# A change to a kernel

A Trainium2 kernel in Tile for eight cores. Each change is traced through the code before it is run; then its result is given, and at the end why.

## The inputs

From the reference program:

~~~python
D_MODEL = 2048
BATCH = 1
SEQ = 256
DEPTH = 1
HEAD_DIM = 128
N_HEADS_FOX = 8
N_HEADS_DIL = 8
D_FOX = N_HEADS_FOX * HEAD_DIM
D_DIL = N_HEADS_DIL * HEAD_DIM
MIX_WIDTH = D_FOX + D_DIL
D_IN_PROJ = 3 * D_FOX + N_HEADS_FOX + 3 * D_DIL
D_FF = 256 * (-(-8 * D_MODEL // (3 * 256)))
PLE_DIM = 256
Q_BLOCK = 128
DILATED_PATTERNS = ((128, 1), (512, 4), (2048, 16))
N_REL_BUCKETS = 32
REL_MAX_DISTANCE = 2048
RMS_EPS = 1e-6
NEG_INF = -1e30
kernel_name = "hybrid_fox_dilated_macaron_block"
_drawn_inputs = setup_float32
def setup_float32(seed: int = 0) -> dict:
    key = jax.random.key(0)
    ks = jax.random.split(key, 24)
    nrm = lambda k, shape, s: jax.random.normal(k, shape, jnp.float32) * s
    gain = lambda k: 1.0 + 0.05 * jax.random.normal(k, (DEPTH, D_MODEL), jnp.float32)
    return {
        "x": nrm(ks[0], (BATCH, SEQ, D_MODEL), 1.0),
        "p": nrm(ks[1], (DEPTH, BATCH, SEQ, PLE_DIM), 1.0),
        "norm_ffn1": gain(ks[2]),
        "ffn1_w_gate": nrm(ks[3], (DEPTH, D_MODEL, D_FF), D_MODEL ** -0.5),
        "ffn1_w_up": nrm(ks[4], (DEPTH, D_MODEL, D_FF), D_MODEL ** -0.5),
        "ffn1_w_down": nrm(ks[5], (DEPTH, D_FF, D_MODEL), D_FF ** -0.5),
        "norm_mix": gain(ks[6]),
        "w_in": nrm(ks[7], (DEPTH, D_MODEL, D_IN_PROJ), D_MODEL ** -0.5),
        "b_f": 2.0 + nrm(ks[8], (DEPTH, N_HEADS_FOX), 0.1),
        "w_o": nrm(ks[9], (DEPTH, MIX_WIDTH, D_MODEL), MIX_WIDTH ** -0.5),
        "norm_ffn2": gain(ks[10]),
        "ffn2_w_gate": nrm(ks[11], (DEPTH, D_MODEL, D_FF), D_MODEL ** -0.5),
        "ffn2_w_up": nrm(ks[12], (DEPTH, D_MODEL, D_FF), D_MODEL ** -0.5),
        "ffn2_w_down": nrm(ks[13], (DEPTH, D_FF, D_MODEL), D_FF ** -0.5),
        "norm_ple": gain(ks[14]),
        "w_ple_gate": nrm(ks[15], (DEPTH, D_MODEL, D_MODEL), D_MODEL ** -0.5),
        "w_ple_proj": nrm(ks[16], (DEPTH, PLE_DIM, D_MODEL), PLE_DIM ** -0.5),
        "rel_table": nrm(ks[17], (N_REL_BUCKETS, N_HEADS_DIL), 0.5),
        "norm_final": 1.0 + 0.05 * jax.random.normal(ks[18], (D_MODEL,), jnp.float32),
    }
def setup_float32(seed=0):
    import zlib
    import numpy as np
    out = dict(_drawn_inputs(seed))
    spreads = {}
    factors = {'norm_ffn1': 2.674,
     'b_f': 24.752,
     'norm_ffn2': 3.314,
     'norm_ple': 52.91,
     'norm_mix': 6.443}
    for name, (base, spread) in spreads.items():
        noise = np.random.default_rng([zlib.crc32(name.encode()), seed]).standard_normal(out[name].shape)
        drawn = base * np.exp(spread * noise) if base else spread * noise
        out[name] = __import__('jax').numpy.asarray(drawn.astype(out[name].dtype))
    for name, factor in factors.items():
        out[name] = (out[name] * factor).astype(out[name].dtype)
    return out
def setup_inputs():
    return {k: jnp.asarray(v).astype(jnp.bfloat16) for k, v in setup_float32(0).items()}
~~~

## The kernel

This version passes the check below. Parts that the changes do not touch are left out, as marked.

~~~python
import math
import numpy as np
import concourse.bass as bass
from concourse import mybir
from concourse.libnrt import PhysicalAddress, get_dma_mask_from_physical, logical_to_physical_core_id
BF = mybir.dt.bfloat16
F32 = mybir.dt.float32
FH = mybir.dt.float16
HS = 1.0 / 16
ALU = mybir.AluOpType
ACTF = mybir.ActivationFunctionType
PE = mybir.EngineType.PE
POOL = mybir.EngineType.Pool
D, S, FF = 2048, 256, 704
# ... lines 15 to 18 left out
def input_shard_spec():
    col = (None, None, CORES)
    row = (None, CORES, None)
    return {
        "ffn1_w_gate": col, "ffn1_w_up": col, "ffn1_w_down": row,
        "ffn2_w_gate": col, "ffn2_w_up": col, "ffn2_w_down": row,
        "w_ple_gate": col, "w_ple_proj": col,
        "norm_mix": (None, CORES), "norm_ffn2": (None, CORES), "norm_ple": (None, CORES),
        "norm_final": (CORES,), "w_o": row,
    }
def _peers(arm):
    me = arm.logical % 8
    base = arm.logical - me
    ps = int(arm) % 128
    out = []
    for r in range(8):
        pd = logical_to_physical_core_id(base + r, arm.node_id_4, trn_type="TRN2")
        assert pd // 8 == ps // 8
        mask = sum(1 << e for e in ENGINES[(ps ^ pd) % 8])
        assert mask & ~get_dma_mask_from_physical(ps, pd) == 0
        out.append((r, PhysicalAddress.from_phys(pd), mask))
    return me, out
def _bucket(d):
    me, nb, mx = 16, 32, 2048
    dd = np.maximum(d, 1).astype(np.float32)
    large = me + (np.log(dd / np.float32(me)) / np.float32(math.log(mx / me)) * np.float32(nb - me)).astype(np.int32)
    large = np.minimum(large, nb - 1)
    return np.where(d < me, d, large)
def kernel(tc, ins, outs):
    nc = tc.nc
    pe, act, dve, pool_e, sp = nc.tensor, nc.scalar, nc.vector, nc.gpsimd, nc.sync
    out = outs[0]
    pid = sp.partition_id()
    u = np.arange(383) - 127
    dist = 128 - u
    oh = np.zeros((2, 32, 384), np.float32)
    for m in range(383):
        if dist[m] >= 0:
            oh[1, _bucket(np.array([dist[m]]))[0], m] = 1.0
    p_i, j_i = np.arange(128)[:, None], np.arange(256)[None, :]
    dd = 128 + p_i - j_i
    cnt = ((dd >= 0) & (dd <= 128)).astype(int) + ((dd >= 0) & (dd % 4 == 0)) + ((dd >= 0) & (dd % 16 == 0))
    lnc = np.where(cnt > 0, np.log(np.maximum(cnt, 1)), -1e30)
    causal = np.where(dd >= 0, 0.0, -1e30)
    k_i, q_i = np.arange(128)[:, None], np.arange(128)[None, :]
    tri = np.concatenate([-(k_i <= q_i).astype(np.float32), -np.ones((128, 128))], axis=1)
    import ml_dtypes
    base_d = nc.inline_tensor(np.stack([causal, lnc]).astype(np.float32), name="cbase")
    tri_d = nc.inline_tensor(np.stack([tri, 0 * tri]).astype(np.float16), name="ctri")
    oh_d = nc.inline_tensor(oh.astype(ml_dtypes.bfloat16), name="conehot")
    id_d = nc.inline_tensor(np.eye(128).astype(ml_dtypes.bfloat16), name="cident")
    from contextlib import ExitStack
# ... lines 71 to 77 stand in the diff
        DR = ctx.enter_context(tc.tile_pool(name="dr", bufs=1, space=bass.MemoryType.DRAM))
        def mm(shape=(128, 512), dt=F32):
            return MM.tile(list(shape), dt, name="mmt", tag="mm")
        def aux(shape=(128, 512), dt=F32):
            return AUX.tile(list(shape), dt, name="auxt", tag="aux")
        kind = pid // 4
        Sync = mybir.DependencyInfo(mybir.DependencyClass.Sync, mybir.DependencyReason.SCHED_ONLY)
        window = []
        def load(o, i, paced=0):
            d = sp.dma_start(out=o, in_=i)
# ... lines 88 to 93 stand in the diff
        xt = [xt2[:, h, :] for h in range(2)]
        load(xt[0], ins["x"][0, 0:128, :])
        g1r = P.tile([16, 128], BF, name="g1r")
        act.dma_start(out=g1r[:], in_=ins["norm_ffn1"][0, :].rearrange("(k p) -> k p", p=128))
        xT2 = P.tile([128, 2, 16, 128], BF, name="xT2", tag="xT")
        xT = [xT2[:, h, :, :] for h in range(2)]
        def gu_tile(n, c):
            wg, wu = ins[f"ffn{n}_w_gate"], ins[f"ffn{n}_w_up"]
            t = WGU.tile([128, 2, 2 * FF], BF, name="wgut", tag="wgu")
            if n == 1 and c == 0:
                for k in range(2):
                    rows = slice(k * 128, (k + 1) * 128)
                    load(t[:, k, 0:FF], wg[0, rows, :])
                    load(t[:, k, FF:2 * FF], wu[0, rows, :])
                return t
            rows = slice(c * 256, (c + 1) * 256)
            load(t[:, :, 0:FF], wg[0, rows, :].rearrange("(k p) f -> p k f", p=128), 2 * (n == 2))
            load(t[:, :, FF:2 * FF], wu[0, rows, :].rearrange("(k p) f -> p k f", p=128), 2 * (n == 2))
            return t
        def down_tiles(n):
# ... lines 114 to 120 stand in the diff
            return dn
        gu1 = [gu_tile(1, 0)]
        load(xt[1], ins["x"][0, 128:256, :])
        gu1 += [gu_tile(1, c) for c in range(1, 8)]
        tcol = P.tile([32, 2], BF, name="tcol")
        bft = P.tile([128, 2], BF, name="bft")
        ohs = P.tile([32, 384], BF, name="ohs")
        hsel = (pid % 4) * 2
        with nc.allow_non_contiguous_dma(reason="two columns"):
            load(tcol[:], ins["rel_table"][:, bass.ds(hsel, 2)])
            load(bft[:], ins["b_f"][0:1, bass.ds(hsel, 2)].to_broadcast([128, 2]))
        load(ohs[:], oh_d[bass.ds(kind, 1), :, :].rearrange("o p f -> (o p) f"))
        base = P.tile([128, 256], F32, name="base")
        load(base[:], base_d[bass.ds(kind, 1), :, :].rearrange("o p f -> (o p) f"))
        tris = P.tile([128, 256], FH, name="tris")
        load(tris[:], tri_d[bass.ds(kind, 1), :, :].rearrange("o p f -> (o p) f"))
        dn1 = down_tiles(1)
        xo = [P.tile([128, 256], BF, name=f"xo{h}") for h in range(2)]
        for h in range(2):
            load(xo[h][:], ins["x"][0, h * 128:(h + 1) * 128, bass.ds(pid * 256, 256)])
        gs = P.tile([128, 3, 2], BF, name="gs")
        for i, nme in enumerate(("norm_mix", "norm_ffn2", "norm_ple")):
            load(gs[:, i, :], ins[nme][0, :].rearrange("(k p) -> p k", p=128))
        win = [P.tile([128, 8, 776], BF, name=f"win{i}") for i in range(2)]
        shift = pid * 256 + kind * 2056
        for i in range(2):
# ... lines 147 to 153 stand in the diff
        idh = P.tile([128, 128], FH, name="idh")
        dve.tensor_copy(idh[:], idb[:])
        id2 = P.tile([128, 128], BF, name="id2")
        dve.tensor_scalar(id2[:], idb[:], 2.0 * HS, None, ALU.mult)
        zeros = P.tile([128, 512], BF, name="zeros")
        dve.memset(zeros[:], 0.0)
# ... lines 160 to 179 stand in the diff
                 for i, t in enumerate(agr_f)]
# ... lines 181 to 208 stand in the diff
                dve.tensor_copy(t[:], ps[:])
                rho[h] = t
            rho, inv, rho_later = {}, {}, {}
            def turn_x(h):
                for q in range(4):
                    ps = mm([128, 512], BF) if h == 0 else aux([128, 512], BF)
                    for k in range(4):
                        kt = q * 4 + k
                        pe.transpose(ps[:, k * 128:(k + 1) * 128], xt2[:, h, kt * 128:(kt + 1) * 128], idb[:])
                    dst, src = xT[h][:, q * 4:q * 4 + 4, :], ps[:].rearrange("p (k t) -> p k t", k=4)
                    if q == 1 and h == 0:
                        dve.tensor_copy(dst, src)
                    else:
                        act.copy(dst, src)
            def warm(n):
                ps = aux()
                for _ in range(n):
                    pe.matmul(ps[:], zeros[:, 0:128], zeros[:], start=True, stop=True)
            def stats_x(h):
                sq = W2.tile([128, D], BF, name="sqx", tag="snd")
# ... lines 229 to 237 stand in the diff
            def gu_alloc():
                return [mm(), mm(), mm()]
            cuts = [(0, 512), (512, 1024), (1024, 1408)]
            def gu_step(bk, src, gu, kt):
                for b, (lo, hi) in zip(bk, cuts):
                    w = gu[kt // 2][:, kt % 2, lo:hi]
                    pe.matmul(b[:, 0:hi - lo], src(kt), w.bitcast(FH) if gu is gu1 else w, start=kt == 0, stop=kt == 15)
            def ffn_act(bk, r):
                s = W2.tile([128, FF], F32, name="silu", tag="silu")
                hh = W2.tile([128, FF], FH, name="hh", tag="hh")
                act.activation(s[:, 0:512], bk[0][:, 0:512], ACTF.Silu, scale=r[:])
                act.activation(s[:, 512:704], bk[1][:, 0:192], ACTF.Silu, scale=r[:])
                rh = W2.tile([128, 1], F32, name="rhs", tag="rhs")
                dve.tensor_scalar(rh[:], r[:], HS, None, ALU.mult)
# ... lines 252 to 260 stand in the diff
                dve.tensor_copy(hT[:, 0:3, :], ps[:, 0:3, :])
# ... lines 262 to 313 stand in the diff
                return src
            def rstd_gathered(s, h):
                ss = P.tile([128, 1], F32, name=f"ss{s}{h}")
                dve.tensor_reduce(ss[:], agr[s, h][:, :, 128],
# ... lines 318 to 327 stand in the diff
            pe.transpose(psg[:], g1r[:], idb[0:16, 0:16])
            g1f = P.tile([128, 16], F32, name="g1f")
            dve.tensor_copy(g1f[:], psg[:])
            turn_x(0)
            bkA, bkB = gu_alloc(), gu_alloc()
            stepA = lambda kt: gu_step(bkA, lambda k: xT[0][:, k, :], gu1, kt)
            stepB = lambda kt: gu_step(bkB, lambda k: xT[1][:, k, :], gu1, kt)
            for kt in range(2):
                scaled(kt)
                stepA(kt)
            turn_x(1)
            for kt in range(2):
                stepB(kt)
            for kt in range(2, 10):
                scaled(kt)
                stepA(kt)
                stepB(kt)
            for kt in range(10, 16):
                scaled(kt)
                stepA(kt)
            stats_x(0)
            hA = ffn_act(bkA, rst[0, 0])
# ... lines 350 to 367 stand in the diff
            load(pt[:], ins["p"][0, 0].rearrange("(h p) f -> p h f", p=128))
# ... lines 369 to 406 stand in the diff
            qT, rt, rpair = {}, {}, {}
            qk_cols = [(0, 256), (128, 384)]
            def vf_alloc():
# ... lines 410 to 422 stand in the diff
                rp = P.tile([128, 2], FH, name=f"rp{h}")
                dve.scalar_tensor_tensor(z[:, 0, :], b[:, 256:258], r[:], bff[:], ALU.mult, ALU.add)
                dve.scalar_tensor_tensor(z[:, 1, :], z[:, 0, :], -1.0, z[:, 0, :], ALU.mult, ALU.min)
                act.activation(z[:, 2, :], z[:, 1, :], ACTF.Exp)
                act.activation(z[:, 2, :], z[:, 2, :], ACTF.Ln, bias=1.0)
                dve.tensor_copy(rp[:, 0:1], r[:])
                dve.tensor_tensor(out=rp[:, 1:2], in0=r[:], in1=rp[:, 0:1], op=ALU.subtract)
                v = P.tile([128, 2, 128], FH, name=f"v{h}")
                act.activation(v[:].rearrange("p a b -> p (a b)"), b[:, 0:256], ACTF.Copy, scale=r[:])
                dve.scalar_tensor_tensor(z[:, 3, :], z[:, 0, :], 0.0, z[:, 2, :], ALU.min, ALU.subtract)
                dve.tensor_copy(hl[:, 0:2], z[:, 3, :])
                dve.tensor_tensor(out=hl[:, 2:4], in0=z[:, 3, :], in1=hl[:, 0:2], op=ALU.subtract)
                lfb[h], vt[h], rpair[h] = hl, v, rp
            def attn_r(h):
                ps = aux([128, 128])
                for i in range(2):
                    pe.matmul(ps[:], rpair[h][:, i:i + 1].to_broadcast([128, 128]), idh[:], start=i == 0, stop=i == 1)
                t = P.tile([128, 128], F32, name=f"rt{h}")
                act.copy(t[:], ps[:])
                rt[h] = t
                qT[h] = P.tile([128, 2, 128], FH, name=f"qT{h}")
            def attn_qk(b, h, hd):
                dve.scalar_tensor_tensor(qT[h][:, hd, :], b[:, 0, :], SCALE, rt[h][:], ALU.mult, ALU.mult)
                dve.tensor_tensor(out=kT[:, hd, h * 128:(h + 1) * 128], in0=b[:, 1, :], in1=rt[h][:], op=ALU.mult)
            def attn_scores(h):
                nk = h + 1
                n = nk * 128
                sps = aux([128, 2, 256])
                for hd in range(2):
                    pe.matmul(sps[:, hd, 0:n], qT[h][:, hd, :], kT[:, hd, 0:n], start=True, stop=False)
                    for b in range(nk):
                        for part in range(2):
                            i = part * 2 + hd
                            pe.matmul(sps[:, hd, b * 128:n], lfb[b][:, i:i + 1].to_broadcast([128, 128]),
                                      tris[:, 0:n - b * 128], start=False, stop=b == nk - 1 and part == 1)
                sm = W2.tile([128, 2, 256], F32, name="sm", tag="silu")
                nm = W2.tile([128, 2], F32, name="nm", tag="nm")
                e = W2.tile([128, 2, 256], FH, name="e", tag="hh")
                den = W2.tile([128, 2], F32, name="den", tag="den")
                rd = W2.tile([128, 2], F32, name="rd", tag="rd")
                en = W2.tile([128, 2, 256], FH, name="en", tag="en")
                for hd in range(2):
                    dve.tensor_tensor(out=sm[:, hd, 0:n], in0=sps[:, hd, 0:n], in1=bias[:, hd, 256 - n:256], op=ALU.add)
                    dve.tensor_reduce(nm[:, hd:hd + 1], sm[:, hd, 0:n], mybir.AxisListType.X, ALU.max, negate=True)
                    act.activation(e[:, hd, 0:n], sm[:, hd, 0:n], ACTF.Exp, bias=nm[:, hd:hd + 1],
                                   accum_out=den[:, hd:hd + 1])
                for hd in range(2):
                    dve.reciprocal(rd[:, hd:hd + 1], den[:, hd:hd + 1])
                    dve.tensor_scalar(en[:, hd, 0:n], e[:, hd, 0:n], rd[:, hd:hd + 1], None, ALU.mult)
                return en
            def attn_pT(h, en):
                nk = h + 1
                ps = aux([128, 4, 128], FH)
                for hd in range(2):
                    for b in range(nk):
                        pe.transpose(ps[:, hd * nk + b, :], en[:, hd, b * 128:(b + 1) * 128], idh[:])
                t = W2.tile([128, 4, 128], FH, name="pT", tag="pT")
                dve.tensor_copy(t[:, 0:nk, :], ps[:, 0:nk, :])
                act.copy(t[:, nk:2 * nk, :], ps[:, nk:2 * nk, :])
                return t
            def attn_pv(h, t):
                nk = h + 1
                ps = aux([128, 2, 128])
                for hd in range(2):
                    for b in range(nk):
                        pe.matmul(ps[:, hd, :], vt[b][:, hd, :], t[:, hd * nk + b, :], start=b == 0, stop=b == nk - 1)
                oT = W2.tile([128, 2, 128], FH, name="oT", tag="oT")
                dve.tensor_copy(oT[:, 0, :], ps[:, 0, :])
# ... lines 491 to 547 stand in the diff
            hA = ffn_act(bkA, rA)
            rB = rstd_gathered(1, 1)
            bkB = gu_alloc()
# ... lines 551 to 572 stand in the diff
                for k in range(2):
                    pe.transpose(ps[:, 2 * h + k, :], pt[:, h, k * 128:(k + 1) * 128], idb[:])
            dve.tensor_copy(pT[:].rearrange("p a b c -> p (a b) c"), ps[:])
            projh = {}
            for h in range(2):
                ps = aux([128, 256])
                for k in range(2):
                    pe.matmul(ps[:], pT[:, h, k, :], wpp[:, k, :], start=k == 0, stop=k == 1)
                projh[h] = P.tile([128, 256], F32, name=f"projh{h}")
                act.mul(projh[h][:], ps[:], 0.5)
            def x3_tokens(h):
                xb = W2.tile([128, 2, 128], BF, name="xb", tag="xb")
                pool_e.tensor_copy(xb[:], xres[2, h][:])
                ps = mm([128, 256])
                for k in range(2):
                    pe.matmul(ps[:, k * 128:(k + 1) * 128], xb[:, k, :], idb[:], start=True, stop=True)
# ... lines 589 to 626 stand in the diff
~~~

## The check

Each version is built for the chip and then run in the instruction-level simulator with its race detector on. The run must end, and the outputs must be finite and agree with the reference within bounds. A version can fail by a data race, a semaphore race, a deadlock, NaN or inf, wrong values, a read of memory that it has not written, or a refusal by the build. The simulator fills memory that was never written with NaN and refuses most reads of bytes that still belong to an earlier tile. Tile gives a tile its slot at its first write; tiles of one tag take their slots in the order in which the code first writes them, while other ready work may be reordered; a deadlock over slots is found when the kernel is built. The race detector takes semaphore waits and drains, with what follows from them, as order. Queue order serves between TensorE's matmuls and transposes, except in the row-tile case below; on another engine it does not order a compute instruction's write after an earlier compute instruction's read, whatever the distance. It also counts as data races, when nothing orders them, two engines on one PSUM bank and 32-partition quadrant, reads included; two matmuls from different row tiles of one tiling mode into one bank and quadrant; and two Pool instructions in which different Q7 cores both read or both write the same 16 partitions, the cores being counted from each operand's start partition. A wait on an engine's compute instruction covers its earlier compute instructions. Most reads of SBUF or PSUM bytes last written under another tensor's name are refused, padding included.

## Change 1, to the kernel above

~~~diff
--- before.py
+++ after.py
@@ -71,7 +71,7 @@
     with ExitStack() as ctx:
         P = ctx.enter_context(tc.sbuf_pool(name="persist", bufs=1))
         WGU = ctx.enter_context(tc.sbuf_pool(name="wgu", bufs=8))
-        WD = ctx.enter_context(tc.sbuf_pool(name="wd", bufs=6))
+        WD = ctx.enter_context(tc.sbuf_pool(name="wd", bufs=5))
         W2 = ctx.enter_context(tc.sbuf_pool(name="work", bufs=2))
         MM = ctx.enter_context(tc.psum_pool(name="mm", bufs=6))
         AUX = ctx.enter_context(tc.psum_pool(name="aux", bufs=2))
@@ -88,6 +88,12 @@
             if paced:
                 tc.add_manual_dep(d.ins, window[-paced].ins.name, Sync, reason="leave the DMA engines to the exchanges")
             window.append(d)
+        wd5 = [P.tile([128, D], BF, name=f"wd5{n}") for n in range(2)]
+        for t in wd5:
+            pool_e.memset(t[64:128, :], 0.0)
+        hTs = [P.tile([128, 6, 128], FH, name=f"hT{h}") for h in range(2)]
+        for h in range(2):
+            pool_e.memset(hTs[h][64:128, 5, :], 0.0)
         idb = P.tile([128, 128], BF, name="idb")
         act.dma_start(out=idb[:], in_=id_d[:, :])
         xt2 = P.tile([128, 2, D], BF, name="xt2", tag="xw")
@@ -114,7 +120,7 @@
             wdn = ins[f"ffn{n}_w_down"]
             dn = []
             for c in range(6):
-                t = WD.tile([128, D], BF, name="wdt", tag="wd")
+                t = WD.tile([128, D], BF, name="wdt", tag="wd") if c < 5 else wd5[n - 1]
                 n_r = 128 if c < 5 else 64
                 load(t[0:n_r, :], wdn[0, c * 128:c * 128 + n_r, :], 2 * (n == 2))
                 dn.append(t)
@@ -147,7 +153,7 @@
             rows = slice(i * 1024, (i + 1) * 1024)
             for c in range(3):
                 load(win[i][:, :, c * 256:(c + 1) * 256],
-                     ins["w_in"][0, rows, bass.ds(shift + c * 1024, 256)].rearrange("(k p) f -> p k f", p=128), 3)
+                     ins["w_in"][0, rows, bass.ds(shift + c * 1024, 256)].rearrange("(k p) f -> p k f", p=128), 2)
             with nc.allow_non_contiguous_dma(reason="two columns"):
                 load(win[i][:, :, 768:770],
                      ins["w_in"][0, rows, bass.ds(hsel + 3072, 2)].rearrange("(k p) f -> p k f", p=128))
@@ -160,20 +166,26 @@
         ones = P.tile([128, 1], BF, name="ones")
         dve.memset(ones[:], 1.0)
         rst = {}
-        def rstd_of(ss, name):
+        def rstd_of(ss, name, eng=pool_e):
             xh = P.tile([128, 2], F32, name=name + "x")
             r = P.tile([128, 1], F32, name=name)
             dve.tensor_scalar(xh[:, 0:1], ss, 1.0 / D, EPS, ALU.mult, ALU.add)
             I32 = mybir.dt.int32
             dve.tensor_scalar(r[:].bitcast(I32), xh[:, 0:1].bitcast(I32), 1, None, ALU.logical_shift_right)
-            dve.tensor_scalar(xh[:, 1:2], xh[:, 0:1], 0.5, None, ALU.mult)
-            dve.tensor_scalar(r[:].bitcast(I32), r[:].bitcast(I32), -1, 0x5F3759DF - (1 << 31), ALU.mult, ALU.add)
+            pool = eng is pool_e
+            dve.tensor_scalar(xh[:, 1:2], xh[:, 0:1], -0.5 if pool else 0.5, None, ALU.mult)
+            dve.tensor_scalar(r[:].bitcast(I32), r[:].bitcast(I32), -1, 0x5F3759DF - (0 if pool else 1 << 31), ALU.mult, ALU.add)
             for _ in range(3):
-                dve.scalar_tensor_tensor(xh[:, 0:1], r[:], xh[:, 1:2], r[:], ALU.mult, ALU.mult)
-                dve.scalar_tensor_tensor(r[:], xh[:, 0:1], 1.5, r[:], ALU.subtract, ALU.mult)
+                if pool:
+                    eng.tensor_tensor(out=xh[:, 0:1], in0=r[:], in1=r[:], op=ALU.mult)
+                    eng.tensor_scalar(xh[:, 0:1], xh[:, 0:1], xh[:, 1:2], 1.5, ALU.mult, ALU.add)
+                    eng.tensor_tensor(out=r[:], in0=r[:], in1=xh[:, 0:1], op=ALU.mult)
+                else:
+                    eng.scalar_tensor_tensor(xh[:, 0:1], r[:], xh[:, 1:2], r[:], ALU.mult, ALU.mult)
+                    eng.scalar_tensor_tensor(r[:], xh[:, 0:1], 1.5, r[:], ALU.subtract, ALU.mult)
             return r
         ag_sem = {}
-        n_ex = 14
+        n_ex = 64
         a2a_b = [P.tile([128, 8, 256], FH, name=f"a2a{h}") for h in range(2)]
         agr_f = [P.tile([128, 8, 129], F32, name=f"agr{h}") for h in range(4)]
         agr_b = [t[:].rearrange("p r c -> p (r c)").bitcast(FH if i < 2 else BF).rearrange("p (r c) -> p r c", r=8)
@@ -181,28 +193,35 @@
         a2a = {(s, h): a2a_b[h] for s in range(3) for h in range(2)}
         agr = {(s, h): agr_f[h] for s in range(3) for h in range(2)}
         fin = agr_f[2:]
+        for t in fin:
+            pool_e.memset(t[:], 0.0)
         shared = [t[:] for t in a2a_b + agr_f]
         with tc.collective(replica_groups=[list(range(8))], shared_outs=shared, sems=n_ex) as cc, \
-                tc.manual_schedule(engines={PE, mybir.EngineType.Activation, mybir.EngineType.DVE, mybir.EngineType.SP}):
+                tc.manual_schedule(engines={PE, mybir.EngineType.Activation, mybir.EngineType.DVE, mybir.EngineType.SP, POOL}):
             slot = iter(range(n_ex))
-            def exchange(dst, src_of):
-                sem = cc.sems[next(slot)]
+            def exchange(buf, dst_of, src_of, src, to=range(8)):
+                sem, sent = cc.sems[next(slot)], cc.sems[next(slot)]
                 for arm in tc.SwitchCoreId([POOL], n=512):
                     me, peers = _peers(arm)
-                    cc.remote_dma_fused([
-                        bass.RemoteDMATransfer(
-                            dma_engine_mask=m, srcs=[src_of(r)],
-                            dsts=[bass.Dst(dst[:, me, :], rid=pa.rid, pnc=pa.pnc, write_sem=sem.sem)],
-                            alu_op=bass.HOSTGEN_ALU_COPY)
-                        for r, pa, m in peers])
-                cc.wait_inc(sem, 16, acquire=[dst[:]], expected_ns=3300)
+                    out = [bass.RemoteDMATransfer(
+                        dma_engine_mask=m, srcs=[src_of(r)],
+                        dsts=[bass.Dst(dst_of(me), rid=pa.rid, pnc=pa.pnc, write_sem=sem.sem)],
+                        alu_op=bass.HOSTGEN_ALU_COPY) for r, pa, m in peers if r in to]
+                    cc.remote_dma_fused(out, local_sem=sent)
+                    cc.wait_inc(sent, 2 * len(out), acquire_for_writing=[src])
+                    if me in to:
+                        cc.wait_inc(sem, 16, acquire=[buf])
+            def send_partials(s, h, snd, p=None):
+                cols = slice(0, 256) if p is None else slice(p * 128, (p + 1) * 128)
+                exchange(a2a_b[h][:, :, cols], lambda me: a2a_b[h][:, me, cols], lambda r: snd[:, r, cols], snd[:, :, cols])
+            def send_message(buf, msgf, p=None, to=range(8)):
+                ws = slice(0, 129) if p is None else (slice(0, 64), slice(64, 129))[p]
+                exchange(buf[:, :, ws], lambda me: buf[:, me, ws], lambda r: msgf[:, ws], msgf[:, ws], to)
             def rho_of(s, h, r):
                 rb = W2.tile([128, 128], BF, name="rb", tag="rb")
                 dve.tensor_copy(rb[:], r[:].to_broadcast([128, 128]))
-                inv = P.tile([128, 1], F32, name=f"inv{s}{h}")
-                dve.reciprocal(inv[:], rb[:, 0:1])
-                return rb, inv
-            def rho_tile(s, h, rb):
+                inv[h] = P.tile([128, 1], F32, name=f"inv{s}{h}")
+                dve.reciprocal(inv[h][:], rb[:, 0:1])
                 ps = aux([128, 128])
                 pe.matmul(ps[:], rb[:], idb[:], start=True, stop=True)
                 t = P.tile([128, 128], F32, name=f"rho{h}", tag=f"rho{h}")
@@ -229,9 +248,7 @@
                 ss = P.tile([128, 1], F32, name=f"ssx{h}")
                 act.activation(sq[:], xt[h], ACTF.Square, accum_out=ss[:])
                 rst[0, h] = r = rstd_of(ss[:], f"r0{h}")
-                rb, inv[h] = rho_of(0, h, r)
-                turn_rho = lambda: rho_tile(0, h, rb)
-                rho_later[h] = turn_rho
+                rho_later[h] = lambda: rho_of(0, h, r)
             def scaled(kt):
                 w = gu1[kt // 2][:, kt % 2, :]
                 dve.tensor_scalar(w.bitcast(FH), w, g1f[:, kt:kt + 1], None, ALU.mult)
@@ -252,9 +269,9 @@
                 dve.scalar_tensor_tensor(hh[:, 0:320], bk[1][:, 192:512], rh[:], s[:, 0:320], ALU.mult, ALU.mult)
                 dve.scalar_tensor_tensor(hh[:, 320:704], bk[2][:, 0:384], rh[:], s[:, 320:704], ALU.mult, ALU.mult)
                 return hh
-            def h_transpose(hh):
+            def h_transpose(hh, h):
                 ps = aux([128, 6, 128], FH)
-                hT = W2.tile([128, 6, 128], FH, name="hT", tag="hT")
+                hT = hTs[h]
                 for k in range(6):
                     n_r = 128 if k < 5 else 64
                     pe.transpose(ps[0:n_r, k, :], hh[:, k * 128:k * 128 + n_r], idh[:])
@@ -262,52 +279,57 @@
                 act.copy(hT[:, 3:5, :], ps[:, 3:5, :])
                 act.copy(hT[0:64, 5, :], ps[0:64, 5, :])
                 return hT
-            def proj_step(n, nk, lhs, rhs, snd):
+            def proj_step(n, nk, lhs, rhs, snd, fast=False):
                 b = mm()
                 for k in range(nk):
-                    pe.matmul(b[:], lhs(k), rhs(k, n), start=k == 0, stop=k == nk - 1)
-                dst = snd[:, 2 * n:2 * n + 2, :].rearrange("p a b -> p (a b)")
-                if n % 2:
-                    act.copy(dst, b[:])
+                    w = rhs(k).rearrange("p (r b c) -> p r b c", r=8, b=2)
+                    pe.matmul(b[:].rearrange("p (r c) -> p r c", r=4), lhs(k), w[:, 4 * (n % 2):4 * (n % 2) + 4, n // 2, :],
+                              start=k == 0, stop=k == nk - 1)
+                dst = snd[:, 4 * (n % 2):4 * (n % 2) + 4, (n // 2) * 128:(n // 2 + 1) * 128]
+                src = b[:].rearrange("p (r c) -> p r c", r=4)
+                if fast:
+                    dve.tensor_copy(dst[:, 0:2, :], src[:, 0:2, :])
+                    act.copy(dst[:, 2:4, :], src[:, 2:4, :])
+                elif n % 2:
+                    act.copy(dst, src)
                 else:
-                    dve.tensor_copy(dst, b[:])
-            def down_steps(hT, dn, snd):
-                def kk(k):
-                    return 128 if k < 5 else 64
-                return [lambda n=n: proj_step(n, 6, lambda k: hT[0:kk(k), k, :],
-                                              lambda k, n: dn[k][0:kk(k), n * 512:(n + 1) * 512], snd) for n in range(4)]
+                    dve.tensor_copy(dst, src)
+            def down_steps(hT, dn, snd, fast=False):
+                return [lambda n=n: proj_step(n, 6, lambda k: hT[:, k, :], lambda k: dn[k][:], snd, fast) for n in range(4)]
             def new_send():
                 return W2.tile([128, 8, 256], FH, name="snd", tag="snd")
             xres = {}
-            def reduce_and_gather(s, h):
-                rc = a2a[s, h]
-                ps = aux([128, 2, 128])
-                for kt in range(2):
-                    if s == 0:
-                        pe.matmul(ps[:, kt, :], xo[h][:, kt * 128:(kt + 1) * 128], id2[:], start=True, stop=False)
-                    for r in range(8):
-                        pe.matmul(ps[:, kt, :], rc[:, r, kt * 128:(kt + 1) * 128], idh[:],
-                                  start=s != 0 and r == 0, stop=r == 7)
-                xr = P.tile([128, 2, 128], F32, name=f"xr{s}{h}")
-                msgf = W2.tile([128, 129], F32, name="msg", tag="msg")
-                msg = msgf[:].bitcast(FH)
-                sq = W2.tile([128, 2, 128], BF, name="sq", tag="sq")
+            msgs, sqs = {}, {}
+            def reduce_piece(s, h, p, send=True):
+                if p == 0:
+                    xres[s, h] = P.tile([128, 2, 128], F32, name=f"xr{s}{h}")
+                    msgs[h] = W2.tile([128, 129], F32, name="msg", tag="msg")
+                    sqs[h] = W2.tile([128, 2, 128], BF, name="sq", tag="sq")
+                xr, msgf, sq = xres[s, h], msgs[h], sqs[h]
+                cols = slice(p * 128, (p + 1) * 128)
+                ps = aux([128, 128])
                 if s == 0:
-                    act.mul(xr[:], ps[:], 0.5 / HS)
+                    pe.matmul(ps[:], xo[h][:, cols], id2[:], start=True, stop=False)
+                for r in range(8):
+                    pe.matmul(ps[:], a2a_b[h][:, r, cols], idh[:], start=s != 0 and r == 0, stop=r == 7)
+                if s == 0:
+                    act.mul(xr[:, p, :], ps[:], 0.5 / HS)
                 elif s == 1:
-                    dve.tensor_tensor(out=xr[:], in0=ps[:], in1=xres[s - 1, h][:], op=ALU.add)
+                    dve.tensor_tensor(out=xr[:, p, :], in0=ps[:], in1=xres[s - 1, h][:, p, :], op=ALU.add)
                 else:
-                    dve.scalar_tensor_tensor(xr[:], ps[:], 0.5 / HS, xres[s - 1, h][:], ALU.mult, ALU.add)
-                xres[s, h] = xr
-                act.activation(sq[:], xr[:], ACTF.Square)
-                for kt in range(2):
-                    dve.scalar_tensor_tensor(msg[:, kt * 128:(kt + 1) * 128], xr[:, kt, :], gsf[:, s, kt:kt + 1], rho[h][:],
-                                             ALU.mult, ALU.mult)
-                p2 = aux([128, 1])
-                for kt in range(2):
-                    pe.matmul(p2[:], sq[:, kt, :], ones[:], start=kt == 0, stop=kt == 1)
-                dve.tensor_copy(msgf[:, 128:129], p2[:])
-                exchange(agr[s, h], lambda r: msgf[:])
+                    dve.scalar_tensor_tensor(xr[:, p, :], ps[:], 0.5 / HS, xres[s - 1, h][:, p, :], ALU.mult, ALU.add)
+                act.activation(sq[:, p, :], xr[:, p, :], ACTF.Square)
+                dve.scalar_tensor_tensor(msgf[:].bitcast(FH)[:, cols], xr[:, p, :], gsf[:, s, p:p + 1], rho[h][:],
+                                         ALU.mult, ALU.mult)
+                if p == 1:
+                    p2 = aux([128, 1])
+                    for k in range(2):
+                        pe.matmul(p2[:], sq[:, k, :], ones[:], start=k == 0, stop=k == 1)
+                    dve.tensor_copy(msgf[:, 128:129], p2[:])
+                if send:
+                    send_message(agr_f[h], msgf, p)
+                elif p == 1:
+                    send_message(agr_f[h], msgf)
             def gathered(s, h):
                 def src(kt):
                     return agr_b[h][:, kt // 2, (kt % 2) * 128:(kt % 2 + 1) * 128]
@@ -318,10 +340,8 @@
                                   mybir.AxisListType.X, ALU.add)
                 r = rstd_of(ss[:], f"r{s + 1}{h}")
                 e = P.tile([128, 1], F32, name=f"re{s + 1}{h}")
-                dve.tensor_tensor(out=e[:], in0=r[:], in1=inv[h][:], op=ALU.mult)
-                if s < 2:
-                    rb, inv[h] = rho_of(s + 1, h, r)
-                    rho_later[h] = lambda: rho_tile(s + 1, h, rb)
+                pool_e.tensor_tensor(out=e[:], in0=r[:], in1=inv[h][:], op=ALU.mult)
+                rho_later[h] = lambda: rho_of(s + 1, h, r)
                 return e
             warm(10)
             psg = aux([128, 16], BF)
@@ -350,18 +370,18 @@
             stats_x(1)
             for kt in range(10, 14):
                 stepB(kt)
-            hTA = h_transpose(hA)
+            hTA = h_transpose(hA, 0)
             for kt in range(14, 16):
                 stepB(kt)
             wo = P.tile([128, 2, D], BF, name="wo", tag="xT")
             for k in range(2):
-                load(wo[:, k, :], ins["w_o"][0, k * 128:(k + 1) * 128, :], 3)
+                load(wo[:, k, :], ins["w_o"][0, k * 128:(k + 1) * 128, :], 2)
             gu2 = [gu_tile(2, c) for c in range(8)]
             dn2 = down_tiles(2)
             wpg = P.tile([128, 16, 256], BF, name="wpg", tag="xw")
             for i in range(2):
                 load(wpg[:, i * 8:(i + 1) * 8, :],
-                     ins["w_ple_gate"][0, i * 1024:(i + 1) * 1024, :].rearrange("(k p) f -> p k f", p=128), 3)
+                     ins["w_ple_gate"][0, i * 1024:(i + 1) * 1024, :].rearrange("(k p) f -> p k f", p=128), 2)
             wpp = P.tile([128, 2, 256], BF, name="wpp")
             load(wpp[:], ins["w_ple_proj"][0].rearrange("(k p) f -> p k f", p=128))
             pt = P.tile([128, 2, 256], BF, name="pt")
@@ -369,38 +389,47 @@
             gf = P.tile([128, 256], BF, name="gf")
             load(gf[:], ins["norm_final"][None, :].to_broadcast([128, 256]))
             hB = ffn_act(bkB, rst[0, 1])
-            sA = new_send()
-            dA = down_steps(hTA, dn1, sA)
-            dA[0]()
-            rho_later[0]()
-            rho_later[1]()
+            tbs = []
+            for hd in range(2):
+                tb = P.tile([32, 128], BF, name=f"tb{hd}")
+                dve.tensor_copy(tb[:], tcol[:, hd:hd + 1].to_broadcast([32, 128]))
+                tbs.append(tb)
             gsf = P.tile([128, 3, 2], F32, name="gsf")
             dve.tensor_copy(gsf[:], gs[:])
             bff = P.tile([128, 2], F32, name="bff")
             dve.tensor_copy(bff[:], bft[:])
+            sA = new_send()
+            dA = down_steps(hTA, dn1, sA)
+            dA[0]()
+            dA[1]()
+            send_partials(0, 0, sA, 0)
+            dA[2]()
+            rho_later[0]()
             vrep = W2.tile([128, 2, 383], BF, name="vrep", tag="silu")
             scr = DR.tile([128 * 766 + 512], BF, name="scr")
             for hd in range(2):
-                tb = P.tile([32, 128], BF, name=f"tb{hd}")
-                dve.tensor_copy(tb[:], tcol[:, hd:hd + 1].to_broadcast([32, 128]))
                 pv = aux([128, 384])
-                pe.matmul(pv[:], tb[:], ohs[:], start=True, stop=True)
+                pe.matmul(pv[:], tbs[hd][:], ohs[:], start=True, stop=True)
                 act.copy(vrep[:, hd, :], pv[:, 0:383])
+            dA[3]()
+            send_partials(0, 0, sA, 1)
+            hTB = h_transpose(hB, 1)
+            sB = new_send()
+            dB = down_steps(hTB, dn1, sB)
+            dB[0]()
             pool_e.dma_start(out=scr[0:128 * 766].rearrange("(p f) -> p f", f=766), in_=vrep[:].rearrange("p a b -> p (a b)"))
+            rho_later[1]()
+            dB[1]()
+            send_partials(0, 1, sB, 0)
+            reduce_piece(0, 0, 0)
+            dB[2]()
+            reduce_piece(0, 0, 1)
             toep = W2.tile([128, 2, 256], BF, name="toep", tag="sm2")
             for hd in range(2):
                 o = hd * 383 + 127
                 pool_e.dma_start(out=toep[:, hd, :], in_=scr[o:o + 128 * 765].rearrange("(p f) -> p f", f=765)[:, 0:256])
-            for st in dA[1:]:
-                st()
-            exchange(a2a[0, 0], lambda r: sA[:, r, :])
-            hTB = h_transpose(hB)
-            sB = new_send()
-            dB = down_steps(hTB, dn1, sB)
-            dB[0](); dB[1](); dB[2]()
-            reduce_and_gather(0, 0)
             dB[3]()
-            exchange(a2a[0, 1], lambda r: sB[:, r, :])
+            send_partials(0, 1, sB, 1)
             vt, lfb = {}, {}
             bias = P.tile([128, 2, 256], F32, name="bias")
             kT = P.tile([128, 2, 256], FH, name="kT")
@@ -410,13 +439,12 @@
                 return mm([128, 258])
             def vf_step(b, src, kt):
                 pe.matmul(b[:], src(kt), win[kt // 8][:, kt % 8, 512:770], start=kt == 0, stop=kt == 15)
-            def qk_head(src, hd):
-                b = mm([128, 2, 128])
-                for i in range(2):
-                    c = qk_cols[hd][i]
-                    for kt in range(16):
-                        pe.matmul(b[:, i, :], win[kt // 8][:, kt % 8, c:c + 128], src(kt), start=kt == 0, stop=kt == 15)
-                return b
+            def qk_alloc():
+                return mm([128, 2, 128])
+            def qk_part(b, src, hd, i):
+                c = qk_cols[hd][i]
+                for kt in range(16):
+                    pe.matmul(b[:, i, :], win[kt // 8][:, kt % 8, c:c + 128], src(kt), start=kt == 0, stop=kt == 15)
             def attn_lf(b, h, r):
                 z = P.tile([128, 4, 2], F32, name=f"z{h}")
                 hl = P.tile([128, 4], FH, name=f"hl{h}")
@@ -491,57 +519,67 @@
                 act.copy(oT[:, 1, :], ps[:, 1, :])
                 return oT
             def wo_steps(oT, snd):
-                return [lambda n=n: proj_step(n, 2, lambda k: oT[:, k, :], lambda k, n: wo[:, k, n * 512:(n + 1) * 512], snd)
-                        for n in range(4)]
-            rA = rstd_gathered(0, 0)
+                return [lambda n=n: proj_step(n, 2, lambda k: oT[:, k, :], lambda k: wo[:, k, :], snd) for n in range(4)]
             for hd in range(2):
                 dve.tensor_tensor(out=bias[:, hd, :], in0=toep[:, hd, :], in1=base[:], op=ALU.add)
+            reduce_piece(0, 1, 0)
+            rA = rstd_gathered(0, 0)
             srcA, srcB = gathered(0, 0), gathered(0, 1)
             vfA = vf_alloc()
-            for kt in range(16):
-                vf_step(vfA, srcA, kt)
+            for i in range(16):
+                vf_step(vfA, srcA, i)
+            qkA0 = qk_alloc()
+            qk_part(qkA0, srcA, 0, 0)
             attn_lf(vfA, 0, rA)
-            qkA0 = qk_head(srcA, 0)
+            reduce_piece(0, 1, 1)
+            qk_part(qkA0, srcA, 0, 1)
             attn_r(0)
             attn_qk(qkA0, 0, 0)
-            reduce_and_gather(0, 1)
-            qkA1 = qk_head(srcA, 1)
+            qkA1 = qk_alloc()
+            qk_part(qkA1, srcA, 1, 0)
+            qk_part(qkA1, srcA, 1, 1)
             attn_qk(qkA1, 0, 1)
+            rB = rstd_gathered(0, 1)
             vfB = vf_alloc()
-            for kt in range(6):
-                vf_step(vfB, srcB, kt)
+            for i in range(6):
+                vf_step(vfB, srcB, i)
             enA = attn_scores(0)
-            rB = rstd_gathered(0, 1)
-            for kt in range(6, 16):
-                vf_step(vfB, srcB, kt)
+            for i in range(6, 16):
+                vf_step(vfB, srcB, i)
+            pTA = attn_pT(0, enA)
+            qkB0 = qk_alloc()
+            qk_part(qkB0, srcB, 0, 0)
+            oTA = attn_pv(0, pTA)
+            qk_part(qkB0, srcB, 0, 1)
             rho_later[0]()
-            pTA = attn_pT(0, enA)
-            qkB0 = qk_head(srcB, 0)
-            oTA = attn_pv(0, pTA)
             attn_lf(vfB, 1, rB)
             sA = new_send()
             for st in wo_steps(oTA, sA):
                 st()
-            exchange(a2a[1, 0], lambda r: sA[:, r, :])
+            send_partials(1, 0, sA)
             attn_r(1)
             attn_qk(qkB0, 1, 0)
-            qkB1 = qk_head(srcB, 1)
+            qkB1 = qk_alloc()
+            qk_part(qkB1, srcB, 1, 0)
+            qk_part(qkB1, srcB, 1, 1)
             attn_qk(qkB1, 1, 1)
             enB = attn_scores(1)
             rho_later[1]()
-            reduce_and_gather(1, 0)
+            reduce_piece(1, 0, 0)
+            reduce_piece(1, 0, 1)
             pTB = attn_pT(1, enB)
             oTB = attn_pv(1, pTB)
             sB = new_send()
             for st in wo_steps(oTB, sB):
                 st()
-            exchange(a2a[1, 1], lambda r: sB[:, r, :])
+            send_partials(1, 1, sB)
             rA = rstd_gathered(1, 0)
             bkA = gu_alloc()
             srcA = gathered(1, 0)
             for kt in range(8):
                 gu_step(bkA, srcA, gu2, kt)
-            reduce_and_gather(1, 1)
+            reduce_piece(1, 1, 0, send=False)
+            reduce_piece(1, 1, 1, send=False)
             for kt in range(8, 16):
                 gu_step(bkA, srcA, gu2, kt)
             rho_later[0]()
@@ -551,22 +589,29 @@
             srcB = gathered(1, 1)
             for kt in range(6):
                 gu_step(bkB, srcB, gu2, kt)
-            hTA = h_transpose(hA)
+            hTA = h_transpose(hA, 0)
             for kt in range(6, 16):
                 gu_step(bkB, srcB, gu2, kt)
             rho_later[1]()
             hB = ffn_act(bkB, rB)
             sA = new_send()
-            for st in down_steps(hTA, dn2, sA):
-                st()
-            exchange(a2a[2, 0], lambda r: sA[:, r, :])
-            hTB = h_transpose(hB)
+            dA = down_steps(hTA, dn2, sA)
+            dA[0]()
+            dA[1]()
+            dA[2]()
+            hTB = h_transpose(hB, 1)
+            dA[3]()
+            send_partials(2, 0, sA)
             sB = new_send()
-            dB = down_steps(hTB, dn2, sB)
-            dB[0](); dB[1](); dB[2]()
-            reduce_and_gather(2, 0)
+            dB = down_steps(hTB, dn2, sB, True)
+            dB[0]()
+            dB[1]()
+            send_partials(2, 1, sB, 0)
+            dB[2]()
+            reduce_piece(2, 0, 0, send=False)
+            reduce_piece(2, 0, 1, send=False)
             dB[3]()
-            exchange(a2a[2, 1], lambda r: sB[:, r, :])
+            send_partials(2, 1, sB, 1)
             pT = P.tile([128, 2, 2, 128], BF, name="ppT")
             ps = aux([128, 4, 128], BF)
             for h in range(2):
@@ -589,38 +634,42 @@
                 x3 = W2.tile([128, 256], F32, name="x3", tag="x3")
                 dve.tensor_copy(x3[:], ps[:])
                 return x3
-            def ple(h, x3):
-                r = rstd_gathered(2, h)
+            def ple_mm(h, order):
+                src = gathered(2, h)
+                ps = mm([128, 256])
+                for i, kt in enumerate(order):
+                    pe.matmul(ps[:], src(kt), wpg[:, kt, :], start=i == 0, stop=i == 15)
+                return ps
+            def ple_out(h, ps, x3, r):
                 rh = P.tile([128, 1], F32, name=f"rh{h}")
                 dve.tensor_scalar(rh[:], r[:], 0.5, None, ALU.mult)
-                src = gathered(2, h)
-                ps = mm([128, 256])
-                for kt in range(16):
-                    pe.matmul(ps[:], src(kt), wpg[:, kt, :], start=kt == 0, stop=kt == 15)
                 t = W2.tile([128, 256], F32, name="tnh", tag="silu")
                 act.activation(t[:], ps[:], ACTF.Tanh, scale=rh[:])
                 dve.scalar_tensor_tensor(t[:], t[:], 1.0, projh[h][:], ALU.add, ALU.mult)
                 dve.tensor_tensor(out=t[:], in0=t[:], in1=x3[:], op=ALU.add)
                 msgf = W2.tile([128, 129], F32, name="fmsg", tag="msg")
-                msg = msgf[:].bitcast(BF)
                 sq = W2.tile([128, 256], BF, name="fsq", tag="fsq")
                 act.activation(sq[:], t[:], ACTF.Square, accum_out=msgf[:, 128:129])
-                dve.tensor_tensor(out=msg[:, 0:256], in0=t[:], in1=gf[:], op=ALU.mult)
-                exchange(fin[h], lambda r_: msgf[:])
+                dve.tensor_tensor(out=msgf[:].bitcast(BF)[:, 0:256], in0=t[:], in1=gf[:], op=ALU.mult)
+                send_message(fin[h], msgf, to=[0])
             def finish(h):
                 ss = P.tile([128, 1], F32, name=f"ssf{h}")
-                dve.tensor_reduce(ss[:], fin[h][:, :, 128],
-                                  mybir.AxisListType.X, ALU.add)
-                r = rstd_of(ss[:], f"rf{h}")
+                dve.tensor_reduce(ss[:], fin[h][:, :, 128], mybir.AxisListType.X, ALU.add)
+                r = rstd_of(ss[:], f"rf{h}", dve if h else pool_e)
                 o = W2.tile([128, 8, 256], BF, name="o", tag="snd")
-                dve.tensor_scalar(o[:, 0:4, :], agr_b[2 + h][:, 0:4, 0:256], r[:], None, ALU.mult)
-                sp.dma_start(out=out[0, h * 128:(h + 1) * 128, 0:1024], in_=o[:, 0:4, :].rearrange("p a b -> p (a b)"))
-                act.activation(o[:, 4:8, :], agr_b[2 + h][:, 4:8, 0:256], ACTF.Copy, scale=r[:])
-                act.dma_start(out=out[0, h * 128:(h + 1) * 128, 1024:2048], in_=o[:, 4:8, :].rearrange("p a b -> p (a b)"))
+                dve.tensor_scalar(o[:, 0:5, :], agr_b[2 + h][:, 0:5, 0:256], r[:], None, ALU.mult)
+                sp.dma_start(out=out[0, h * 128:(h + 1) * 128, 0:1280], in_=o[:, 0:5, :].rearrange("p a b -> p (a b)"))
+                act.activation(o[:, 5:8, :], agr_b[2 + h][:, 5:8, 0:256], ACTF.Copy, scale=r[:])
+                act.dma_start(out=out[0, h * 128:(h + 1) * 128, 1280:2048], in_=o[:, 5:8, :].rearrange("p a b -> p (a b)"))
+            reduce_piece(2, 1, 0)
+            reduce_piece(2, 1, 1)
             x3A = x3_tokens(0)
-            ple(0, x3A)
-            reduce_and_gather(2, 1)
+            rA = rstd_gathered(2, 0)
+            zA = ple_mm(0, range(16))
+            ple_out(0, zA, x3A, rA)
             x3B = x3_tokens(1)
+            rB = rstd_gathered(2, 1)
+            zB = ple_mm(1, [*range(0, 16, 2), *range(1, 16, 2)])
+            ple_out(1, zB, x3B, rB)
             finish(0)
-            ple(1, x3B)
             finish(1)
~~~

### Trace

1. The diff in order.
 - WD goes from 6 to 5 bufs. `wd5` ×2 and `hTs` ×2 become persistent, and Pool memsets rows 64:128 of each.
 - `load` pacing changes from 3 to 2.
 - `rstd_of` runs its Newton steps on Pool by default. `n_ex` goes from 14 to 64.
 - `fin` (agr_f[2:]) is memset on Pool over all 128 partitions.
 - POOL joins `manual_schedule`. `exchange` takes two semaphores and waits inside the arms.
 - `rho_of` absorbs `rho_tile`.
 - `proj_step` orders columns by half. Chunk 5 of the down product uses 128 rows.
 - `reduce_piece` replaces `reduce_and_gather`. The main sequence is reordered.
 - `send_message(fin[h], msgf, to=[0])` sends the final message to core 0 only. The `finish` split becomes 5/3.

2. Space. WD falls by 4096 bytes per partition and `wd5` adds 8192. `hTs` adds 2·1536 and the W2 tag hT removes the same. Net growth is 4 KiB. The printed tiles come to about 197 KiB of 208, so space closes.

3. Chunk 5. Does `lhs(5) = hT[:, 5, :]` read unwritten rows? `pool_e.memset(hTs[h][64:128, 5, :], 0.0)` writes rows 64:128 under the same name, and `act.copy(hT[0:64, 5, :], ...)` writes the rest. For weights, `load(t[0:n_r, :], ...)` fills 0:64 and the memset fills 64:128. Zero times zero adds nothing, so the values close.

4. `proj_step`. Step n=0 writes `snd[:, 0:4, 0:128]`, n=1 `snd[:, 4:8, 0:128]`, n=2 `snd[:, 0:4, 128:256]` and n=3 `snd[:, 4:8, 128:256]`. Weight columns are r·256 + b·128 + c, which matches. `send_partials(0, 0, sA, 0)` after `dA[1]()` therefore has all of half 0. With `fast`, DVE and ACT read one bank; Tile serializes a same-bank pair of engines within one tensor.

5. Semaphores. Stage 0 has 4 partial and 4 message exchanges, stage 1 has 2 and 2, stage 2 has 3 and 3, and the finals are 2. That makes 20 exchanges and 40 semaphores of 64, each used once. Eight transfers give `sent` 16 and the receiver 16, that is, 2 each. For `to=[0]` the sender waits for 2 and core 0 waits for 16 from eight senders. No semaphore is shared by two exchanges, so no wait can be met by a foreign increment.

6. Remote overwrites. Can a peer's stage-1 partial land in `a2a_b[0]` while this core still reads stage 0? The peer sends it only after using gathered (0,0), which includes this core's piece 1, and that piece depends on its reads of both halves of `a2a_b[0]`. For `agr_f[0]`, a stage-1 message needs this core's stage-1 partial, which follows vfA, qkA0 and qkA1. Stage 2 has the same chain through bkA. Pieces 0:64 and 64:129 in fp32 cover fp16 columns 0:128, then 128:256 with the statistic. Closed.

7. `inv` and `rho`. `rho_later[0]()` and `rho_later[1]()` precede `reduce_piece(0, 0, 0)`, hence both `rstd_gathered(0, ·)`. Stage 1 calls sit before `reduce_piece(1, 0, 0)`, and stage 2 calls before the down steps. Each `inv[h]` matches its stage.

8. Newton on Pool. xh1 = −0.5x, xh0 = r², xh0·xh1 + 1.5, r times that. The constant 0x5F3759DF gives a positive seed near 1.07e9, within int32. The DVE form starts negative and flips sign three times, ending positive. Both are right.

9. Deadlock over order. Pool waits for receipt before it continues. Every core runs the same exchange order. In MM, vfA, qkA0, qkA1, vfB and qkB0 hold five slots; the wo steps take the sixth and then freed ones, since attn_qk and attn_lf readers stand earlier in order. qkB0 is read after the wo steps without needing their slot. Tags msg and snd rotate by two with earlier releases. No cycle shows.

10. Non-zero cores read `fin` in `finish`. The `fin` memset supplies zeros under that name, so nothing is unwritten and rsqrt(EPS) is finite. Their output is zero; which core's output is compared is not printed.

11. The Pool memsets as neighbours. The first four are `pool_e.memset(t[64:128, :], 0.0)` twice and `pool_e.memset(hTs[h][64:128, 5, :], 0.0)` twice, followed by `pool_e.memset(t[:], 0.0)` over `fin`. The check counts cores from each operand's start partition. In a memset starting at 64, core 0 writes partitions 64–79 and core 3 writes 112–127. In the `fin` memset, core 4 writes 64–79 and core 7 writes 112–127. Those are different cores writing the same 16 partitions in two Pool instructions.

12. Is that pair ordered? The four earlier memsets agree among themselves on cores. The `fin` tiles are different persistent tiles, so they share no bytes with `wd5` or `hTs`, and no dependency over bytes orders the pair. The Trainium skill's GPSIMD page states that consecutive Pool instructions are no barrier between Q7 cores: a core starts instruction N+1 when its own share of N is done. Core 4 is idle in a 64-partition memset and may start on 64–79 while core 0 is still writing there.

13. Could some other wait stand between? The `fin` memsets come before the `with tc.collective` line, need no input and follow no printed Pool wait. Readers of `hTs` and `wd5` are PE matmuls far later, so no wait by them leads back to Pool in time. What is printed around lines 160–179 is DVE and tile allocation. If the `fin` memsets were scheduled first, the same pair would meet in the other order. Whether Tile adds a wait for this core layout is not shown.

14. Remaining Pool work is on all 128 partitions: Newton steps, the product `e` in `rstd_gathered`, `xb` copies, scratch DMAs and the sends. It agrees with the `fin` memset on cores.

15. Weighing. Values, slots, semaphores and remote reuse all close. The memset of partitions 64–127 next to a full-height memset, with no printed wait between, meets the stated Pool rule on every schedule unless Tile orders it. The forecast is a data race reported on Pool at the start of the run. Zero outputs on seven cores are a lesser risk.

Verdict before the run: it fails with a data race (chance of passing: 42 in 100).

### Result

The version passed the check.

## Why change 1 passed

A near version deadlocked:

~~~text
concourse.bass_interp.DeadlockException: Deadlock detected!
Tile wdt_478 (needed by I-479, InstDMACopy from kernel.py::87) is waiting for a slot of tag 'wd' of pool 'wd' (bufs=5); all of that tag's slots are held by wdt_166, wdt_168, wdt_170, wdt_172, wdt_174.
If the tiles on a line above must be live at the same time, raise bufs= for their tag or give some of them another tag.
Core 0, ins I-481, InstDMACopy from kernel.py::87 deadlocked waiting for instruction I-479, InstDMACopy from kernel.py::87 to start in instruction I-481
Core 0, ins I-483, InstDMACopy from kernel.py::87 deadlocked waiting for instruction I-479, InstDMACopy from kernel.py::87 to complete in instruction I-483
[cut]
~~~

From that version to this one:

~~~diff
--- before.py
+++ after.py
@@ -89,6 +89,7 @@
                 tc.add_manual_dep(d.ins, window[-paced].ins.name, Sync, reason="leave the DMA engines to the exchanges")
             window.append(d)
-        wd5 = P.tile([128, D], BF, name="wd5")
-        pool_e.memset(wd5[64:128, :], 0.0)
+        wd5 = [P.tile([128, D], BF, name=f"wd5{n}") for n in range(2)]
+        for t in wd5:
+            pool_e.memset(t[64:128, :], 0.0)
         hTs = [P.tile([128, 6, 128], FH, name=f"hT{h}") for h in range(2)]
         for h in range(2):
@@ -120,5 +121,5 @@
             dn = []
             for c in range(6):
-                t = WD.tile([128, D], BF, name="wdt", tag="wd") if c < 5 else wd5
+                t = WD.tile([128, D], BF, name="wdt", tag="wd") if c < 5 else wd5[n - 1]
                 n_r = 128 if c < 5 else 64
                 load(t[0:n_r, :], wdn[0, c * 128:c * 128 + n_r, :], 2 * (n == 2))
~~~

The riskiest place is chunk 5. `gu2` and `dn2 = down_tiles(2)` are written before any `dA` or `dB` step, so FFN2's loads precede FFN1's reads in program order. For chunks 0 to 4 this is safe: `WD.tile(..., tag="wd")` makes new tiles, and `dn1` keeps its own until the `dB` matmuls have read them. A persistent tile has no such renaming. `wd5[n - 1]` gives each FFN its own bytes, so for their chunk-5 weights FFN1's matmuls depend only on FFN1's load and a memset, while FFN2's first five loads can wait for slots.

The near version used one `wd5` for both. FFN2's chunk-5 load, written earlier, becomes the last write before FFN1's `dn[k][:]` reads. Those reads would then wait for a load that stands behind chunks 0 to 4 on SP, which is in `manual_schedule`. Chunk 0 waits for a 'wd' slot held by `dn1`'s five tiles, which the same matmuls must release.

The message fits: `wdt_478` waits while `wdt_166` to `wdt_174` hold all five slots, and I-481 and I-483 queue behind I-479. It does not print the `wd5` edge; the differing lines supply it. The deciding rule, dependence by program order on one tile, comes from the code and Tile's tracking. Found at build, the near failure gives no program for a chip.

The trace in hindsight. The forecast in step 15 went wrong; the core layout in steps 11, 12 and 14 stands. Step 15 said the memset pair races "on every schedule unless Tile orders it", though step 13 had conceded that such a wait was not shown either way. The run reported no race there; the check counts such a pair as a race when nothing orders it, so something orders the pair here, and what does is not shown.

Step 3 checked `wd5`'s zero rows but never asked about its two generations. The order `dn2 = down_tiles(2)` before `dA[0]()` would have shown the risk, and `wd5[n - 1]` its closure. Step 9 covered MM, msg and snd but not 'wd'. It also said Pool waits for receipt; by default `cc.wait_inc` only declares a count and holds no engine.

Step 5 miscounts: stage 1 sends three messages, since (1,0) goes in two pieces and (1,1) whole. That makes 21 exchanges and 42 semaphores, still within 64.

To carry over. When a change moves a tile from a rotating tag to a persistent buffer, check whether a later use's load is written before the earlier use's reads. If so, one shared tile ties those reads to the later load: give each use its own tile, or write the later load after those reads.
